# A change to a kernel

A Trainium2 kernel in raw Bass. Each change is traced through the code before it is run; then its result is given, and at the end why.

## The inputs

From the reference program:

~~~python
D_MODEL = 1024
BATCH = 1
SEQ = 512
DEPTH = 1
DEC_BATCH = 1
DEC_SEQ = 32
PAST_LEN = 128
CHUNK = 64
N_HEADS = D_MODEL // 128
HEAD_DIM = 64
V_DIM = 2 * HEAD_DIM
QK_WIDTH = N_HEADS * 2 * HEAD_DIM
V_WIDTH = N_HEADS * V_DIM
ROT_DIM = HEAD_DIM // 4
ROPE_THETA = 500000.0
ATTN_SCALE = HEAD_DIM ** -0.5
Q_BLOCK = 128
POOL_WINDOWS = (2, 4, 8, 16)
N_POOL_GROUPS = 4
POOL_WIDTH = D_MODEL // 2
POOL_GROUP_DIM = POOL_WIDTH // N_POOL_GROUPS
POOL_BUF = max(POOL_WINDOWS) - 1
N_EXPERT_GROUPS = 4
EXPERTS_PER_GROUP = 4
N_EXPERTS = N_EXPERT_GROUPS * EXPERTS_PER_GROUP
EXPERT_TOP_K = 2
EXPERT_HIDDEN = D_MODEL // 2
IN_WIDTH = POOL_WIDTH + 2 * QK_WIDTH + V_WIDTH + 2 * D_MODEL
IN_SPLITS = (POOL_WIDTH, POOL_WIDTH + QK_WIDTH, POOL_WIDTH + 2 * QK_WIDTH, POOL_WIDTH + 2 * QK_WIDTH + V_WIDTH)
RMS_EPS = 1e-6
kernel_name = 'hybrid_pool_diffattn_hiermoe_stream_step'
~~~

The reference program's inputs, by name, type and shape:

~~~text
x_prompt: float32 [1, 512, 1024]
x_sample: float32 [1, 32, 1024]
cache_k: float32 [1, 1, 128, 8, 128]
cache_v: float32 [1, 1, 128, 8, 128]
state_pool: float32 [1, 1, 15, 512]
norm_mix_g: float32 [1, 1024]
w_in: float32 [1, 1024, 5632]
b_gate: float32 [1, 2048]
lambda_q1: float32 [1, 64]
lambda_k1: float32 [1, 64]
lambda_q2: float32 [1, 64]
lambda_k2: float32 [1, 64]
subln_g: float32 [1, 128]
pool_w: float32 [1, 4, 128, 128]
pool_scale: float32 [1, 512]
w_pool_branch: float32 [1, 512, 1024]
w_attn_branch: float32 [1, 1024, 1024]
w_out: float32 [1, 1024, 1024]
norm_ffn_g: float32 [1, 1024]
w_router_group: float32 [1, 1024, 4]
b_router_group: float32 [1, 4]
w_router_expert: float32 [1, 4, 1024, 4]
b_router_expert: float32 [1, 4, 4]
w_expert_gate: float32 [1, 16, 1024, 512]
w_expert_up: float32 [1, 16, 1024, 512]
w_expert_down: float32 [1, 16, 512, 1024]
final_norm_g: float32 [1024]
~~~

## The kernel

This version passes the check below. Parts that the changes do not touch are left out, as marked.

~~~python
import math
from contextlib import ExitStack
import concourse.bass as bass
import numpy as np
from concourse import mybir
F32 = mybir.dt.float32
F32R = mybir.dt.float32r
I32 = mybir.dt.int32
ALU = mybir.AluOpType
ACT = mybir.ActivationFunctionType
AX = mybir.AxisListType
P = 128
D = 1024
KD = D // P
SEQ, DEC, PAST = 512, 32, 128
TOK = SEQ + DEC
HALF = TOK // 2
NT = 5
LAST = P - DEC
# ... lines 20 to 26 left out
EXPERTS, EG, EPG, HID = 16, 4, 4, 512
# ... lines 28 to 30 left out
TILES_PER_EXPERT = -(-TOK // P)
ROWS = TILES_PER_EXPERT * EXPERTS
# ... lines 33 to 35 left out
SLOT = 1024
RA, S, RM = 4, 4, 24
C_ID, C_COS, C_SIN, C_INV, C_TRI, C_ONE = 0, 128, 288, 448, 508, 636
C_NEGH, C_NEGA, C_IOTA, C_VAL, C_LIST, C_STEP, C_TILE, C_NONE, C_EPS, C_SLOT, C_W = (
    764, 892, 1020, 1036, 1041, 1051, 1055, 1060, 1061, 1062, 1190)
def constants():
    c = np.zeros((P, C_W), np.float32)
    c[:, C_ID:C_ID + P] = np.eye(P)
    pos = np.arange(NT * P).reshape(NT, P)
    pos[4] = np.concatenate([np.arange(SEQ - LAST, SEQ), PAST + np.arange(DEC)])
    inv = np.power(np.float32(THETA), -np.arange(0, ROT, 2, dtype=np.float32) / np.float32(ROT)).astype(np.float32)
    ang = (pos.astype(np.float32)[..., None] * inv).astype(np.float32)
    for col, f in ((C_COS, np.cos), (C_SIN, np.sin)):
# ... lines 49 to 70 left out
def build(nc, a, o):
    base0 = nc.sbuf_base
    base0 = (base0 + 63) // 64 * 64
    K = 1024
    ends = [0]
    def at(name, off, shape, dt=F32):
        n = int(np.prod(shape[1:])) * 4
        ends[0] = max(ends[0], off + n)
        return nc.alloc_sbuf_tensor_at(name, shape, dt, offset=base0 + off)
    def region(off):
        pos = [off]
# ... lines 82 to 85 left out
        take.pos = pos
        return take
    with ExitStack() as ctx:
        sem = lambda n: ctx.enter_context(nc.semaphore(n))
        wh = at("wh", 0, [P, S, SLOT], F32R)
        wl = at("wl", 16 * K, [P, S, SLOT], F32R)
        x = at("x", 32 * K, [P, NT, D])
        small = region(52 * K)
        cst = small("cst", [P, C_W])
# ... lines 95 to 100 left out
        rsx = small("rsx", [P, NT])
# ... lines 102 to 112 left out
        ydi = small("ydi", [P, ROWS], I32)
        wr = small("wr", [P, KD, EG + EXPERTS])
        rb = small("rb", [P, EG + EXPERTS])
# ... lines 116 to 118 left out
        assert small.pos[0] <= 60 * K + 384, small.pos[0]
        HR = 60 * K + 384
# ... lines 121 to 124 left out
        qkh = hr("qkh", [P, 2, TOK], F32R)
        qkl = hr("qkl", [P, 2, TOK], F32R)
# ... lines 127 to 133 left out
        assert hr.pos[0] <= 99 * K, hr.pos[0]
        r0 = region(HR)
        sq = r0("sq", [P, 2, D])
        xn = r0("xn", [P, 2, D])
        r1 = region(HR)
        dd = r1("dd", [P, NG, TOK])
        ddh = r1("ddh", [P, NG, TOK], F32R)
        ddl = r1("ddl", [P, NG, TOK], F32R)
        B1 = r1("B1", [P, NG, UW])
        sg = r1("sg", [P, 2, TOK])
# ... lines 144 to 149 stand in the diff
        xg = r3("xg", [P, 2, D])
        xh = r3("xh", [P, KD, P], F32R)
        xl = r3("xl", [P, KD, P], F32R)
        slot_hot = at("slot_hot", r3.pos[0], [P, 2, NT, P])
        hid = r3("hid", [P, HID])
        hsl = r3("hsl", [P, HID])
# ... lines 156 to 162 stand in the diff
        r4 = region(100 * K + 512)
        plh = r4("plh", [P, NG, TOK], F32R)
        pll = r4("pll", [P, NG, TOK], F32R)
        hTh = at("hTh", 119 * K, [P, KD, TOK], F32R)
        hTl = at("hTl", 136 * K, [P, KD, TOK], F32R)
        mA = at("mA", 153 * K, [P, KD, TOK])
        U = at("U", 153 * K, [P, NG, UW])
        B2 = at("B2", 162 * K, [P, NG - 1, UW])
        gB = at("gB", 170 * K, [P, KD, TOK])
        rawA = at("rawA", 187 * K, [P, RA, SLOT])
        rawM = at("rawM", 99 * K, [P, RM, SLOT])
        r5 = region(195 * K)
        h2T = r5("h2T", [P, KD, P])
        lg = r5("lg", [P, NT, EG + EXPERTS])
        ra = [r5(f"ra{i}", [P, NT, EXPERTS]) for i in range(4)]
        chosen = r5("chosen", [P, 2, NT, EXPERTS])
        pk = r5("pk", [P, 2, NT])
        pj = r5("pj", [P, 2, NT])
        ge = r5("ge", [P, 2, NT, TILES_PER_EXPERT])
        lv = r5("lv", [P, ROWS])
# ... lines 183 to 188 stand in the diff
        fsq = at("fsq", 159 * K, [P, 2, D])
        gb = at("gb", 203 * K, [P, D])
        rot = at("rot", 203 * K, [P, 4, 160])
        asq = at("asq", 203 * K + 2560, [P, 2, P])
        bsq = at("bsq", 203 * K + 3584, [P, P])
        stt = at("stt", 116 * K, [16, POOLW])
        pst = at("pst", 203 * K, [P, 2, POOLW])
        assert ends[0] + base0 <= nc.sbuf_usable_end, (ends[0], base0, nc.sbuf_usable_end)
        ps = ctx.enter_context(nc.psum_tensor("ps", [P, 8, 512], F32))
        h2d = nc.dram_tensor("h2_rows", [TOK, D], F32, kind="Internal").ap()
        yd = nc.dram_tensor("expert_rows", [2 * TOK, D], F32, kind="Internal").ap()
        cst_in, w_small, x_in = sem("cst_in"), sem("w_small"), [sem(f"x_in{t}") for t in range(NT)]
        raw_in = [sem(f"raw_in{i}") for i in range(RA)]
        raw_h = [sem(f"raw_head{i}") for i in range(RA)]
        hi_done, lo_done, mm_done = sem("hi_done"), sem("lo_done"), sem("mm_done")
# ... lines 204 to 215 left out
        an_done, at_mm, at_hi, at_lo = sem("an_done"), sem("at_mm"), sem("at_hi"), sem("at_lo")
        ab_sum, ab_hi, ab_lo, o_mm, o_ev = (sem(n) for n in (
            "ab_sum", "ab_hi", "ab_lo", "o_mm", "o_ev"))
        gb_in, h2_done, h2_mm, h2_ev, lg_mm, gd_done, ge_done, sel_done, pos_mm, hot_done, ls_mm, id_done, xg_clear = (
            sem(n) for n in ("gain_in", "h2_done", "h2_mm", "h2_ev", "lg_mm", "gd_done", "ge_done",
                             "sel_done", "pos_mm", "hot_done", "list_mm", "id_done", "xg_clear"))
        sp_go = sem("sp_go")
        m_raw = [sem(f"m_raw{i}") for i in range(RM)]
# ... lines 224 to 228 left out
        y_out = [sem(f"y_out{i}") for i in range(2)]
        Y0 = (3 * 16, 2 * 16)
# ... lines 231 to 234 left out
        id_m = cst[:, C_ID:C_ID + P]
        col = lambda t: slice(P * t, P * t + P) if t < 4 else slice(TOK - P, TOK)
# ... lines 237 to 255 left out
        O0 = AB0 + 8
        NCH = O0 + 8
        act_jobs = [j for j, (s, _, _) in enumerate(jobs) if s != "pA"]
        dve_jobs = [j for j, (s, _, _) in enumerate(jobs) if s in ("pl", "pA")]
        count = lambda js, j: sum(1 for v in js if v <= j)
        WH = 768
        def words(n):
            if n < H0:
                return 512 if n == jobs[7][2][0] else SLOT
            return WH if n < AB0 else SLOT
        def later_source(n):
            if n < O0:
                m, q = divmod(n - AB0, 2)
                return columns(a["w_attn_branch"][0], 256 * m, 4 * q)
            m, q = divmod(n - O0, 4)
            return a["w_out"][0][2 * P * q:2 * P * (q + 1), 512 * m:512 * (m + 1)].rearrange("(k p) n -> p k n", p=P)
        def head_source(h, k):
            return w_in[P * k:P * (k + 1), Q0:Q0 + 3 * D].rearrange(
                "p (s h c) -> p s h c", s=3, h=HEADS)[:, :, h, :]
        def arrival(n):
            return raw_in[n % RA], 16 * sum(1 for m in range(n + 1) if m % RA == n % RA and not H0 <= m < AB0)
        def raw_view(n, src):
            d = rawA[:, n % RA, 0:words(n)]
            return d.rearrange("p (k n) -> p k n", k=src.shape[1])
# ... lines 280 to 285 stand in the diff
            xp, xs = a["x_prompt"][0], a["x_sample"][0]
            sp.dma_start(x[:, 0, :], xp[0:P]).then_inc(x_in[0], 16)
            sp.dma_start(gb[:], a["norm_mix_g"][0].partition_broadcast(P)).then_inc(gb_in, 16)
            sp.dma_start(cst[:], a["cst"]).then_inc(cst_in, 16)
            def load(n, src):
                if n >= RA:
                    sp.wait_ge(lo_done, n - RA + 1)
                sp.dma_start(raw_view(n, src), src).then_inc(raw_in[n % RA], 16)
            for t in range(1, 4):
                sp.dma_start(x[:, t, :], xp[t * P:(t + 1) * P]).then_inc(x_in[t], 16)
            sp.dma_start(x[0:LAST, 4, :], xp[SEQ - LAST:SEQ]).then_inc(x_in[4], 16)
            sp.dma_start(x[LAST:P, 4, :], xs).then_inc(x_in[4], 16)
# ... lines 298 to 303 left out
            for i, n in enumerate(("lambda_q1", "lambda_k1", "lambda_q2", "lambda_k2")):
                sp.dma_start(lamv[:, i, :], a[n][0].partition_broadcast(P)).then_inc(w_small, 16)
            sp.dma_start(wr[:, :, 0:EG], a["w_router_group"][0].rearrange("(k p) g -> p k g", p=P)).then_inc(w_small, 16)
            for g in range(EG):
                sp.dma_start(wr[:, :, EG + EPG * g:EG + EPG * (g + 1)],
                             a["w_router_expert"][0, g].rearrange("(k p) e -> p k e", p=P)).then_inc(w_small, 16)
            sp.dma_start(rb[:, 0:EG], a["b_router_group"][0].partition_broadcast(P)).then_inc(w_small, 16)
            sp.dma_start(rb[:, EG:20], a["b_router_expert"][0].rearrange("g e -> (g e)").partition_broadcast(P)).then_inc(w_small, 16)
# ... lines 312 to 317 left out
            def load_head(n, h, q):
                sp.wait_ge(lo_done, n - RA + 1)
                sp.sem_inc(sp_go, 1)
                for k in range(2):
                    d = rawA[:, (H0 + q) % RA, 384 * k:384 * k + 384].rearrange("p (s c) -> p s c", s=3)
                    sp.dma_start(d, head_source(h, 2 * q + k)).then_inc(raw_h[(H0 + q) % RA], 16)
# ... lines 324 to 328 left out
            def head_loads(h):
                g = h - 1
                for q in range(4):
# ... lines 332 to 336 left out
                    if q == 0:
# ... lines 338 to 340 left out
                        sp.sem_inc(sp_go, 1)
                        for k in range(2):
                            sp.dma_start(ckv[:, k, :], a[("cache_k", "cache_v")[k]][0, 0, :, g + 1, :]).then_inc(ckv_in, 16)
            def head_out(g):
                sp.wait_ge(rope_done, g + 1)
                sp.sem_inc(sp_go, 1)
                for j, (dp, ds) in enumerate(((new_k, new_ks), (new_v, new_vs))):
                    c = slice(P * (j + 1), P * (j + 2))
                    sp.dma_start(dp[:, g, :].rearrange("(t p) c -> p t c", p=P), qkv[:, 0:4, c]).then_inc(kv_out, 16)
                    sp.dma_start(ds[:, g, :], qkv[LAST:P, 4, c]).then_inc(kv_out, 16)
# ... lines 351 to 357 left out
            for n in range(AB0 + 4, O0):
# ... lines 359 to 361 left out
            sp.dma_start(gb[:], a["norm_ffn_g"][0].partition_broadcast(P)).then_inc(gb_in, 16)
            def moe_load(slot, e, c):
                d = rawM[:, slot, :]
                if c < 8:
                    half, q = divmod(c, 4)
                    d = d.rearrange("p (k m n) -> p k m n", k=2, m=2)
                    for m in range(2):
                        src = moe_src[m][e, 2 * P * q:2 * P * (q + 1), 256 * half:256 * (half + 1)]
                        sp.dma_start(d[:, :, m, :], src.rearrange("(k p) n -> p k n", p=P)).then_inc(m_raw[slot], 16)
                else:
# ... lines 372 to 387 stand in the diff
                moe_load(slot, e, c)
            with sp.Fori(0, EXPERTS // 2 - 1) as ip:
                for par in range(2):
                    for c in range(12):
                        next_load(12 * par + c, 2 * ip + 2 + par, c, 24 * ip + 24 + 12 * par + c)
            for c in range(3):
                next_load(c, 0, c, 12 * EXPERTS + c)
            sp.wait_ge(id_done, 1)
            more = sp.value_load(over[0:1, 0:1], min_val=0, max_val=1)
            with sp.If(more > 0):
                with sp.Fori(1, TILES_PER_EXPERT) as j:
                    with sp.Fori(0, EXPERTS // 2) as eh:
# ... lines 400 to 402 left out
                        nxt = sp.snap((2 * eh + 2) % EXPERTS)
                        for c in range(3):
                            next_load(c, nxt, c, 192 * j + 24 * eh + 24 + c)
                for par in range(2):
                    sp.wait_ge(y_out[par], Y0[par] + 8 * ROWS)
                sp.wait_ge(m_lo, 12 * ROWS + 3)
                for c in range(3):
                    sp.wait_ge(m_raw[c], 32 * (ROWS // 2 + 1))
            for par in range(2):
                sp.wait_ge(y_out[par], Y0[par] + 8 * EXPERTS)
            sp.wait_ge(m_lo, 12 * EXPERTS + 3)
            pairs = yd.rearrange("(t k) d -> t k d", k=2)
            for t in range(4):
                sp.dma_start(fy[:, t], pairs[P * t:P * (t + 1)]).then_inc(fy_in[t], 16)
                if t == 0:
                    sp.dma_start(fy[LAST:P, 4], pairs[SEQ:TOK]).then_inc(fy_in[4], 16)
            for t in range(4):
                sp.wait_ge(f_done, t + 1)
                sp.dma_start(o["y_prompt"][0, t * P:(t + 1) * P], ob[:, t, :]).then_inc(f_out, 16)
                if t == 2:
                    sp.wait_ge(s_done, 1)
                    sp.dma_start(o["y_sample"][0], ob[LAST:P, 4, :]).then_inc(f_out, 16)
            sp.wait_ge(f_out, 16 * NT)
            sp.wait_ge(kv_out, 64 * HEADS)
            for c in range(3):
# ... lines 428 to 436 stand in the diff
                pool.sem_inc(p_go, 1)
                pool.indirect_dma_start(xg[:, par, :], None, h2d[:, :],
                                        bass.IndirectOffsetOnAxis(ap=idn[:, par:par + 1], axis=0),
                                        bounds_check=TOK - 1, oob_is_err=False).then_inc(g_in[par], 16)
            def scatter(i, par):
                pool.wait_ge(y_ev, 2 * i + 3)
                pool.sem_inc(p_go, 1)
                pool.tensor_copy(ydn[:, par:par + 1], ydi[:, bass.ds(i, 1)]).then_inc(p_ch, 1)
                pool.wait_ge(p_ch, 2 * i + 4)
                pool.sem_inc(p_go, 1)
                pool.indirect_dma_start(yd[:, :], bass.IndirectOffsetOnAxis(ap=ydn[:, par:par + 1], axis=0),
                                        yb[:, par, :], None, bounds_check=2 * TOK - 1, oob_is_err=False).then_inc(y_out[par], 16)
# ... lines 449 to 457 stand in the diff
            gather(0, 0, 1)
            gather(1, 1, 2)
            def pair(ip):
                for par in range(2):
                    i = 2 * ip + par
                    pool.wait_ge(xg_mm, i + 1)
                    pool.sem_inc(p_go, 1)
                    gather(i + 2, par, 2 * i + 3)
                    scatter(i, par)
            with pool.Fori(0, EXPERTS // 2) as ip:
                pair(ip)
            more = pool.value_load(over[0:1, 0:1], min_val=0, max_val=1)
            with pool.If(more > 0):
                with pool.Fori(EXPERTS // 2, ROWS // 2) as ip:
                    pair(ip)
            r, xt = slice(LAST, P), x[LAST:P, 4, :]
            pool.wait_ge(gb_in, 48)
            pool.wait_ge(fy_in[4], 16)
            for k in range(2):
                nc.gpsimd.tensor_scalar(fy[r, 4, k, :], fy[r, 4, k, :], wgt[r, 4, k:k + 1], None, ALU.mult).then_inc(s_ch, 1)
                pool.wait_ge(s_ch, 2 * k + 1)
                ins = nc.gpsimd.tensor_tensor(xt, fy[r, 4, k, :], xt, ALU.add)
# ... lines 480 to 484 left out
            nc.gpsimd.tensor_scalar(ob[r, 4, :], xt, rsx[r, 4:5], None, ALU.mult).then_inc(s_ch, 1)
            pool.wait_ge(s_ch, 4)
            nc.gpsimd.tensor_tensor(ob[r, 4, :], ob[r, 4, :], gb[r], ALU.mult).then_inc(s_done, 1)
        @block.scalar
        def _(act):
            def hi(n, w=None):
                if H0 <= n < AB0:
# ... lines 492 to 501 stand in the diff
                    hi(split[0])
                    split[0] += 1
            def root(rows, t, scratch, done):
                roots[0] += 1
                nc.scalar.activation(scratch, x[rows, t, :], ACT.Square, accum_out=rsx[rows, t:t + 1]).then_inc(ach, 1)
                act.wait_ge(ach, roots[0])
                nc.scalar.activation(rsx[rows, t:t + 1], rsx[rows, t:t + 1], ACT.Sqrt, scale=1.0 / D,
                                     bias=cst[rows, C_EPS:C_EPS + 1]).then_inc(done, 1)
            roots, every = [0], slice(0, P)
# ... lines 511 to 515 left out
            for t in range(NT):
# ... lines 517 to 519 left out
                nc.scalar.activation(hTh[:, :, c0:c0 + n0].rearrange("p (b k) n -> p b k n", b=2), v,
                                     ACT.Copy).then_inc(xt_hi, 1)
                split_to(t - 1)
            act.wait_ge(st_mm, 1)
            act.wait_ge(pad_done, 1)
            nc.scalar.activation(U[:, :, BUF + SEQ:US], ps[:, 2, :].rearrange("p (g n) -> p g n", g=4)[:, :, 0:BUF],
                                 ACT.Copy).then_inc(st_ev, 1)
# ... lines 527 to 529 left out
            for j, (stage, i, chunks) in enumerate(jobs):
# ... lines 531 to 538 left out
                else:
                    act.wait_ge(mm_done, chunks[-1] + 1)
                if stage == "u":
# ... lines 542 to 544 left out
                    nc.scalar.activation(U[:, 2 * i:2 * i + 2, US:UW], acc[:, :, 1, n1:HALF], ACT.Copy).then_inc(ws_act, 1)
                elif stage == "gB":
# ... lines 547 to 550 left out
                    if i == 2:
                        act.wait_ge(pool_done, 1)
                        nc.scalar.activation(ddh[:], dd[:], ACT.Copy).then_inc(dh_done, 1)
                elif stage == "last":
                    nc.scalar.activation(pst[96:P, :, :], ps[96:P, b:b + 2, :], ACT.Copy).then_inc(ws_act, 1)
# ... lines 556 to 568 left out
            def hi_head(q, n, rnd, w=WH):
# ... lines 570 to 574 left out
                act.wait_ge(mm_done, n - S + 1)
                nc.scalar.activation(wh[:, sl, 0:w], rawA[:, sl, 0:w], ACT.Copy).then_inc(hi_done, 1)
            def evacuate(h):
                for t in range(NT):
                    if t < 4:
                        act.wait_ge(acc_mm, 4 * h + t + 1)
                    else:
                        act.wait_ge(mm_done, H0 + 4 * h + 4)
# ... lines 583 to 586 left out
                    nc.scalar.activation(qkv[:, t, :], ps[:, t, 0:384], ACT.Copy).then_inc(acc_ev, 1)
            def attend(g, nxt):
# ... lines 589 to 593 left out
                nc.scalar.activation(vh[:, NT, :], ckv[:, 1, :], ACT.Copy).then_inc(vhi_done, 1)
                nxt(3)
                act.wait_ge(tr_mm, 2 * g + 1)
                nc.scalar.activation(qkh[:, :, 0:SEQ], ps[:, 5:7, :], ACT.Copy).then_inc(tr_hi, 1)
                act.wait_ge(tr_mm, 2 * g + 2)
                v = ps[:, 7, 0:2 * P].rearrange("p (m n) -> p m n", m=2)
                nc.scalar.activation(qkh[:, :, SEQ:TOK], v[:, :, LAST:P], ACT.Copy).then_inc(tr_hi, 1)
                nc.scalar.activation(ckh[:], ps[:, 7, 2 * P:3 * P], ACT.Copy).then_inc(tr_hi, 1)
                nxt(4)
                for s in range(NT + 2):
                    if s >= 2:
# ... lines 605 to 607 left out
                        nc.scalar.activation(att[:, s - 2, g, :], ps[:, 7, 0:P], ACT.Copy).then_inc(av_ev, 1)
                    if 1 <= s <= NT:
                        kb = s if s < NT else 2
                        act.wait_ge(ta_mm, NT * g + s)
                        nc.scalar.activation(ath[:, 0:kb, :], ps[:, 7, 0:kb * P].rearrange("p (k n) -> p k n", k=kb),
                                             ACT.Copy).then_inc(ath_done, 1)
# ... lines 614 to 629 left out
            split_to(H0 + 6)
# ... lines 631 to 638 left out
            head(HEADS - 1, SLOT)
            split[0] = AB0 + 3
            attend(HEADS - 1, lambda k: split_to(AB0 + 3))
            act.wait_ge(ms_done, 1)
            nc.scalar.activation(rsa[:], rsa[:], ACT.Sqrt).then_inc(rt_done, 1)
            for t in range(NT):
                act.wait_ge(at_mm, t + 1)
                b, n0, c0 = 2 * (t % 4), P if t < 4 else DEC, P * t
                v = ps[:, b:b + 2, :].rearrange("p b (k n) -> p b k n", k=4)[:, :, :, P - n0:P]
                nc.scalar.activation(hTh[:, :, c0:c0 + n0].rearrange("p (b k) n -> p b k n", b=2), v,
                                     ACT.Copy, scale=sbg[:, 0:1]).then_inc(at_hi, 1)
            for m in range(4):
                split_to(AB0 + 2 * m + 4)
                act.wait_ge(ab_sum, m + 1)
# ... lines 653 to 667 stand in the diff
                slot = 12 * par + c
                act.wait_ge(m_raw[slot], (32 if c < 8 else 16) * (rnd + 1))
                if first:
                    act.wait_ge(mm_done, NCH)
                else:
                    act.wait_ge(m_mm, n - S + 2)
                nc.scalar.activation(wh[:, c % S, :], rawM[:, slot, :], ACT.Copy).then_inc(m_hi, 1)
            def rows_hi(i, par):
                act.wait_ge(xg_mm, i + 1)
                nc.scalar.activation(xh[:].rearrange("p (b k) n -> p b k n", b=2),
                                     ps[:, 2:4, :].rearrange("p b (k n) -> p b k n", k=4), ACT.Copy).then_inc(xg_hi, 1)
            def item(ip, par):
                i = 2 * ip + par
                n0 = 24 * ip + 12 * par
# ... lines 682 to 688 left out
                for half in range(2):
# ... lines 690 to 692 left out
                    if half == 0:
                        ahead(7)
                        act.wait_ge(hid_mm, 2 * i + 1)
                        nc.scalar.activation(hh[:, 0:2, :], ps[:, 4, 0:256].rearrange("p (k n) -> p k n", k=2),
                                             ACT.Copy).then_inc(hid_hi, 1)
# ... lines 698 to 701 left out
                nc.scalar.activation(hh[:, 2:4, :], ps[:, 4, 256:512].rearrange("p (k n) -> p k n", k=2),
                                     ACT.Copy).then_inc(hid_hi, 1)
# ... lines 704 to 707 left out
                act.wait_ge(y_out[par], Y0[par] + 16 * ip)
                for b in range(2):
                    nc.scalar.activation(yb[:, par, 512 * b:512 * b + 512], ps[:, 5 + b, :], ACT.Copy).then_inc(y_ev, 1)
            for c in range(3):
                m_hi_split(c, 0, c, 0, first=True)
            act.sem_inc(y_ev, 1)
            rows_hi(0, 0)
            with act.Fori(0, EXPERTS // 2) as ip:
# ... lines 716 to 719 left out
            with act.If(more > 0):
                with act.Fori(EXPERTS // 2, ROWS // 2) as ip:
                    for par in range(2):
                        item(ip, par)
            for t in range(4):
                act.wait_ge(f_sum, t + 1)
                root(every, t, fsq[:, t % 2, :], f_rt)
                if t == 2:
                    act.wait_ge(s_sum, 1)
                    root(slice(LAST, P), 4, fsq[LAST:P, 1, :], s_rt)
        @block.vector
        def _(dve):
            V = nc.vector
            links = [0]
            def link(ins, base=0):
                links[0] += 1
                ins.then_inc(dch, 1)
                dve.wait_ge(dch, base + links[0])
# ... lines 738 to 744 stand in the diff
                while split[0] <= n:
                    lo(split[0])
                    split[0] += 1
            V.memset(U[:, :, 0:BUF], 0.0).then_inc(pad_done, 1)
            V.memset(idi[:, ROWS:ROWS + 2], 0)
            dve.wait_ge(gb_in, 16)
            def rows_lo(t):
# ... lines 752 to 756 left out
            for t in range(NT + 1):
                if t < NT:
                    dve.wait_ge(rt_done, t + 1)
                    link(V.reciprocal(rsx[:, t:t + 1], rsx[:, t:t + 1]))
                    if t >= 2:
                        dve.wait_ge(xt_mm, t - 1)
                    V.scalar_tensor_tensor(out=xn[:, t % 2, :], in0=x[:, t, :], scalar=rsx[:, t:t + 1], in1=gb[:],
                                           op0=ALU.mult, op1=ALU.mult).then_inc(xn_done, 1)
                if t:
# ... lines 766 to 768 left out
                    split_to(t - 2)
# ... lines 770 to 777 left out
            V.scalar_tensor_tensor(out=nlam[:], in0=lame[:, 1:2], scalar=-LAM_INIT, in1=lame[:, 0:1],
                                   op0=ALU.add, op1=ALU.subtract).then_inc(lam_done, 1)
# ... lines 780 to 803 left out
            for j, (stage, i, chunks) in enumerate(jobs):
# ... lines 805 to 823 left out
                if stage == "pA":
                    dve.wait_ge(ws_act, count(act_jobs, j))
                    dve.wait_ge(mm_done, chunks[-1] + 1)
                    V.tensor_tensor(mA[:, 2 * i:2 * i + 2, :].rearrange("p c (h n) -> p c h n", h=2), acc,
                                    sg[:].rearrange("p c (h n) -> p c h n", h=2), ALU.mult).then_inc(ws_dve, 1)
            def lo_head(q, n, w=WH):
                sl = (H0 + q) % S
                dve.wait_ge(hi_done, n + 1)
                V.tensor_tensor(wl[:, sl, 0:w], rawA[:, sl, 0:w], wh[:, sl, 0:w].bitcast(F32),
                                ALU.subtract).then_inc(lo_done, 1)
            per_head = 1 + 5 * NT
            def attend(g, base, nxt):
# ... lines 836 to 849 left out
                V.tensor_tensor(x2, tmp[2], tmp[3], ALU.add).then_inc(rope_done, 1)
# ... lines 851 to 855 left out
                V.tensor_tensor(qkl[:, :, 0:SEQ], ps[:, 5:7, :], qkh[:, :, 0:SEQ].bitcast(F32), ALU.subtract).then_inc(tr_lo, 1)
# ... lines 857 to 862 left out
                for s in range(NT + 2):
                    if 1 <= s <= NT:
# ... lines 865 to 872 left out
                        V.scalar_tensor_tensor(out=Am[:, 0:n], in0=E[:, t % 2, 1, 0:n], scalar=rinv[:, t % 2, 1:2],
                                               in1=E[:, t % 2, 0, 0:n], op0=ALU.mult, op1=ALU.add).then_inc(am_done, 1)
# ... lines 875 to 913 left out
            link(V.tensor_scalar(rsa[:], ssa[:], 2.0 ** -40 / P, 2.0 ** -40 * EPS, ALU.mult, ALU.add))
            link(V.tensor_scalar(fin[:], fin[:], -1.0, 1.0, ALU.mult, ALU.add))
            link(V.tensor_tensor(rsa[:], rsa[:], fin[:], ALU.mult))
            link(V.tensor_tensor(rsa[:], rsa[:], isb[:], ALU.add))
            V.tensor_scalar(fin[:], ssb[:], one, 2.0 ** -20, ALU.is_lt, ALU.mult).then_inc(ms_done, 1)
# ... lines 919 to 921 left out
            for t in range(NT + 1):
                if t < NT:
                    V.tensor_tensor(att[:, t], att[:, t], rsa[:, t, :].unsqueeze(2).broadcast_to([P, HEADS, P]),
# ... lines 925 to 930 left out
            for m in range(4):
                b = 4 * (m % 2)
                acc = ps[:, b:b + 4, 0:HALF].rearrange("p (c h) n -> p c h n", c=2)
                four = lambda r: r.rearrange("p c (h n) -> p c h n", h=2)
                split_to(AB0 + 2 * m + 4)
                dve.wait_ge(mm_done, AB0 + 2 * m + 2)
                link(V.tensor_tensor(four(gt[:]), acc, four(gB[:, 2 * m:2 * m + 2, :]), ALU.mult))
                V.tensor_tensor(mA[:, 2 * m:2 * m + 2, :], mA[:, 2 * m:2 * m + 2, :], gt[:], ALU.add).then_inc(ab_sum, 1)
# ... lines 939 to 966 stand in the diff
            def first_max(src, n, m, onehot, scratch):
                link(V.tensor_reduce(m, src, AX.X, ALU.max))
                link(V.tensor_tensor(scratch, src, bc(m, n), ALU.is_equal))
                link(V.tensor_tensor(scratch, scratch, iota[:, :, 0:n], ALU.mult))
                link(V.tensor_reduce(rt[:, 15, :], scratch, AX.X, ALU.min))
                link(V.tensor_tensor(onehot, iota[:, :, 0:n], bc(rt[:, 15, :], n), ALU.is_equal))
            gmax, m1, m2 = rt[:, 0, :], rt[:, 1, :], rt[:, 2, :]
            first_max(gl, EG, gmax, ra[0][:, :, 0:EG], ra[1][:, :, 0:EG])
            link(V.tensor_scalar(ra[0][:, :, 0:EG], ra[0][:, :, 0:EG], -NEG, NEG, ALU.mult, ALU.add))
            link(V.tensor_tensor(ra[1][:].rearrange("p t (g e) -> p t g e", g=EG), el.rearrange("p t (g e) -> p t g e", g=EG),
                                 ra[0][:, :, 0:EG].unsqueeze(3).broadcast_to([P, NT, EG, EPG]), ALU.add))
            first_max(ra[1][:], EXPERTS, m1, chosen[:, 0], ra[3][:])
            link(V.scalar_tensor_tensor(out=ra[2][:], in0=chosen[:, 0], scalar=2 * NEG, in1=ra[1][:], op0=ALU.mult, op1=ALU.add))
            first_max(ra[2][:], EXPERTS, m2, chosen[:, 1], ra[3][:])
            link(V.tensor_tensor(ra[1][:], chosen[:, 0], chosen[:, 1], ALU.add))
            V.tensor_tensor(ra[1][:], ra[1][:], bc(cst[:, C_VAL:C_VAL + NT], EXPERTS), ALU.mult).then_inc(sel_done, 1)
            V.tensor_tensor(rt[:, 8:12, :].rearrange("p g t -> p t g"), gl, bc(gmax, EG), ALU.subtract)
            V.tensor_tensor(rt[:, 12, :], m2, m1, ALU.subtract).then_inc(gd_done, 1)
            kt = lambda r, n: r.unsqueeze(3).broadcast_to([P, 2, NT, n])
            row = lambda c, n: cst[:, c:c + n].unsqueeze(1).unsqueeze(1).broadcast_to([P, 2, NT, n])
# ... lines 987 to 993 stand in the diff
            link(V.tensor_reduce(pj[:], ge[:, :, :, 0:4], AX.X, ALU.add))
            link(V.scalar_tensor_tensor(out=pk[:], in0=pj[:], scalar=float(-P), in1=pk[:], op0=ALU.mult, op1=ALU.add))
            link(V.tensor_tensor(ge[:], kt(pj[:], TILES_PER_EXPERT), row(C_TILE, TILES_PER_EXPERT), ALU.is_equal))
            for k in range(2):
                V.tensor_tensor(item_hot[:, k], ge[:, k].unsqueeze(3).broadcast_to([P, NT, TILES_PER_EXPERT, EXPERTS]),
                                oht[:, k].unsqueeze(2).broadcast_to([P, NT, TILES_PER_EXPERT, EXPERTS]), ALU.mult)
            for k in range(2):
# ... lines 1001 to 1011 stand in the diff
            link(V.tensor_scalar(rt[:, 4, :], rt[:, 12, :], 1.0, None, ALU.add))
            link(V.tensor_tensor(rt[:, 4, :], rt[:, 4, :], rt[:, 3, :], ALU.mult))
            link(V.reciprocal(rt[:, 4, :], rt[:, 4, :]))
            V.tensor_copy(wgt[:, :, 0], rt[:, 4, :])
            V.tensor_tensor(wgt[:, :, 1], rt[:, 4, :], rt[:, 12, :], ALU.mult)
            def item(ip, par):
                i = 2 * ip + par
                n0 = 24 * ip + 12 * par
                def ahead(c):
                    slot = (12 * par + c) % RM
                    dve.wait_ge(m_hi, n0 + c + 1)
                    V.tensor_tensor(wl[:, c % S, :], rawM[:, slot, :], wh[:, c % S, :].bitcast(F32),
# ... lines 1024 to 1026 left out
                for half in range(2):
                    hs = slice(256 * half, 256 * half + 256)
                    kk = slice(2 * half, 2 * half + 2)
# ... lines 1030 to 1033 left out
                    V.tensor_tensor(hl[:, kk, :], ps[:, 4, hs].rearrange("p (k n) -> p k n", k=2),
                                    hh[:, kk, :].bitcast(F32), ALU.subtract).then_inc(hid_lo, 1)
# ... lines 1036 to 1046 left out
            for c in range(3):
                dve.wait_ge(m_hi, c + 1)
                V.tensor_tensor(wl[:, c, :], rawM[:, c, :], wh[:, c, :].bitcast(F32), ALU.subtract).then_inc(m_lo, 1)
            dve.sem_inc(hid_done, 1)
# ... lines 1051 to 1059 left out
            dve.wait_ge(gb_in, 48)
            for t in range(5):
                if t < 4:
# ... lines 1063 to 1065 left out
                    V.scalar_tensor_tensor(out=x[:, t, :], in0=fy[:, t, 1, :], scalar=wgt[:, t, 1:2], in1=x[:, t, :],
                                           op0=ALU.mult, op1=ALU.add).then_inc(f_sum, 1)
# ... lines 1068 to 1073 left out
                if t == 3:
                    dve.wait_ge(s_rt, 1)
                    V.reciprocal(rsx[LAST:P, 4:5], rsx[LAST:P, 4:5]).then_inc(s_inv, 1)
        @block.tensor
        def _(pe):
            T = nc.tensor
            def three(out, sh, sl, mh_, ml_, start, stop, **kw):
                T.matmul(out, sh, mh_, start=start, stop=False, **kw)
                T.matmul(out, sh, ml_, start=False, stop=False, **kw)
                return T.matmul(out, sl, mh_, start=False, stop=stop, **kw)
# ... lines 1084 to 1099 left out
            def stationary(chunk_ids, banks, rhs_h, rhs_l, k_first, k_last):
                k = k_first
                for n in chunk_ids:
                    pe.wait_ge(lo_done, n + 1)
                    sl = n % S
                    for kk in range(4):
                        for c in range(2):
                            wc = slice(256 * kk + P * c, 256 * kk + P * (c + 1))
# ... lines 1108 to 1112 left out
                    ins.then_inc(mm_done, 1)
                return ins
            for j, (stage, i, chunks) in enumerate(jobs):
# ... lines 1116 to 1129 left out
                else:
                    pe.wait_ge(lo_done, chunks[0] + 1)
                    pe.wait_ge(dl_done, 1)
                    sl = chunks[0] % S
                    for c in range(2):
                        wc = slice(P * (2 * i + c), P * (2 * i + c + 1))
# ... lines 1136 to 1139 left out
                    if i == 1:
                        ins.then_inc(mm_done, 1)
            def project(h, j):
                n = H0 + 4 * h + j // 2
                sl, k = (H0 + j // 2) % S, j % 2
                if k == 0:
                    pe.wait_ge(lo_done, n + 1)
                wc = slice(384 * k, 384 * k + 384)
# ... lines 1148 to 1159 left out
                if k == 1:
                    ins.then_inc(mm_done, 1)
            def turn(g):
# ... lines 1163 to 1172 left out
                T.transpose(ps[:, 7, 2 * P:3 * P], ckv[:, 0, :], id_m).then_inc(tr_mm, 1)
# ... lines 1174 to 1218 left out
            def head(h):
# ... lines 1220 to 1223 left out
                for s in range(NT + 2):
                    attend_step(h - 1, s)
                    if s + 3 < KD:
# ... lines 1227 to 1233 left out
            for t in range(NT):
# ... lines 1235 to 1242 left out
                    pe.wait_ge(at_lo, 1)
                for k in range(KD):
                    ins = T.transpose(ps[:, 2 * (t % 4) + k // 4, P * (k % 4):P * (k % 4 + 1)], att[:, t, k, :], id_m)
                ins.then_inc(at_mm, 1)
            pe.wait_ge(at_lo, NT)
            for m in range(4):
# ... lines 1249 to 1297 stand in the diff
                pe.wait_ge(g_in[par], 16 * (ip + 1))
                pe.wait_ge(xg_lo, i)
                for k in range(KD):
                    ins = T.transpose(ps[:, 2 + k // 4, P * (k % 4):P * (k % 4 + 1)], xg[:, par, P * k:P * k + P], id_m)
                ins.then_inc(xg_mm, 1)
            def item(ip, par):
                i = 2 * ip + par
                n0 = 24 * ip + 12 * par
                def up(c):
                    pe.wait_ge(m_lo, n0 + c + 1)
                    for kk in range(2):
                        k = 2 * (c % 4) + kk
                        wc = slice(512 * kk, 512 * kk + 512)
                        ins = three(ps[:, c // 4, :], xh[:, k, :], xl[:, k, :], wh[:, c % S, wc], wl[:, c % S, wc],
                                    k == 0, k == KD - 1)
                    ins.then_inc(m_mm, 1)
                def turn_hidden(half):
                    pe.wait_ge(hid_done, 2 * i + half + 2)
                    for k in range(2 * half, 2 * half + 2):
                        ins = T.transpose(ps[:, 4, P * k:P * k + P], hid[:, P * k:P * k + P], id_m)
                    ins.then_inc(hid_mm, 1)
                def down(k):
                    c = 8 + k
                    pe.wait_ge(m_lo, n0 + c + 1)
                    for b in range(2):
                        wc = slice(512 * b, 512 * b + 512)
                        ins = three(ps[:, 5 + b, :], hh[:, k, :], hl[:, k, :], wh[:, c % S, wc], wl[:, c % S, wc],
# ... lines 1325 to 1342 left out
            pe.sem_inc(m_mm, 1)
# ... lines 1344 to 1378 left out
~~~

## The check

Each version is built for the chip and then run in the instruction-level simulator with its race detector on. The run must end, and the outputs must be finite and agree with the reference within bounds. A version can fail by a data race, a semaphore race, a deadlock, NaN or inf, wrong values, a read of memory that it has not written, or a refusal by the build. The simulator fills memory that was never written with NaN and refuses most reads of bytes that still belong to an earlier tile. The race detector takes semaphore waits and drains, with what follows from them, as order. Queue order serves between TensorE's matmuls and transposes, except in the row-tile case below; on another engine it does not order a compute instruction's write after an earlier compute instruction's read, whatever the distance. It also counts as data races, when nothing orders them, two engines on one PSUM bank and 32-partition quadrant, reads included; two matmuls from different row tiles of one tiling mode into one bank and quadrant; and two Pool instructions in which different Q7 cores both read or both write the same 16 partitions, the cores being counted from each operand's start partition. A wait on an engine's compute instruction covers its earlier compute instructions. Most reads of SBUF or PSUM bytes last written under another tensor's name are refused, padding included.

## Change 1, to the kernel above

~~~diff
--- before.py
+++ after.py
@@ -144,6 +144,7 @@
         r2 = region(HR)
         mh = r2("mh", [P, KD, TOK], F32R)
         ml = r2("ml", [P, KD, TOK], F32R)
+        rsq = at("rsq", r2.pos[0], [P, D])
         gt = r2("gt", [P, 2, TOK])
         assert r2.pos[0] <= 99 * K
         r3 = region(HR)
@@ -156,7 +157,6 @@
         hh = r3("hh", [P, 4, P], F32R)
         hl = r3("hl", [P, 4, P], F32R)
         yb = r3("yb", [P, 2, D])
-        rsq = r3("rsq", [P, D])
         oht = r3("oht", [P, 2, NT, EXPERTS])
         assert r3.pos[0] <= 99 * K, r3.pos[0]
         att = at("att", 99 * K, [P, NT, HEADS, P])
@@ -183,6 +183,9 @@
         lw = r5("lw", [P, ROWS])
         rt = r5("rt", [P, 16, NT])
         assert r5.pos[0] <= 203 * K, r5.pos[0]
+        woh = [at(f"woh{i}", o * K, [P, 2, SLOT], F32R) for i, o in enumerate((99, 119))]
+        wol = [at(f"wol{i}", o * K, [P, 2, SLOT], F32R) for i, o in enumerate((107, 127))]
+        hb = at("hb", 187 * K, [P, 2, D])
         item_hot = at("item_hot", 195 * K, [P, 2, NT, TILES_PER_EXPERT, EXPERTS])
         fy = at("fy", 99 * K, [P, NT, 2, D])
         ob = at("ob", 139 * K, [P, NT, D])
@@ -280,6 +283,11 @@
         new_k, new_v = o["new_k_prompt"][0, 0], o["new_v_prompt"][0, 0]
         new_ks, new_vs = o["new_k_sample"][0, 0], o["new_v_sample"][0, 0]
         moe_src = (a["w_expert_gate"][0], a["w_expert_up"][0], a["w_expert_down"][0])
+        def split_slot(n):
+            if n < O0 + S:
+                return wh[:, n % S, :], wl[:, n % S, :]
+            i, j = divmod(n - O0 - S, 2)
+            return woh[i][:, j, :], wol[i][:, j, :]
         block = ctx.enter_context(nc.Block())
         @block.sync
         def _(sp):
@@ -372,16 +380,21 @@
                     sp.dma_start(d, moe_src[2][e, P * (c - 8):P * (c - 7), :]).then_inc(m_raw[slot], 16)
             for n in range(O0, NCH):
                 load(n, later_source(n))
-                if n == O0 + 3:
-                    sp.wait_ge(ab_lo, 4)
-                for s in range(5 * (n - O0 - 3), min(5 * (n - O0 - 3) + 5, RM - 2)):
-                    if s >= 0:
-                        moe_load(s, s // 12, s % 12)
-            sp.wait_ge(lo_done, NCH)
+            sp.wait_ge(ab_lo, 4)
+            early = [4] + list(range(9, RM - 2))
+            for s in early:
+                moe_load(s, s // 12, s % 12)
+            sp.wait_ge(mm_done, NCH)
+            for s in range(9):
+                if s not in early:
+                    moe_load(s, s // 12, s % 12)
+            sp.wait_ge(h2_done, NT)
+            sp.dma_start(gb[:], a["final_norm_g"].partition_broadcast(P)).then_inc(gb_in, 16)
+            for par in range(2):
+                sp.wait_ge(y_out[par], Y0[par])
+            sp.wait_ge(h2_mm, NT)
             for s in (RM - 2, RM - 1):
                 moe_load(s, 1, s % 12)
-            sp.wait_ge(h2_done, NT)
-            sp.dma_start(gb[:], a["final_norm_g"].partition_broadcast(P)).then_inc(gb_in, 16)
             def next_load(slot, e, c, n):
                 sp.wait_ge(m_lo, n - RM + 1)
                 sp.sem_inc(sp_go, 1)
@@ -428,9 +441,6 @@
                 sp.wait_ge(m_raw[c], 32 * (EXPERTS // 2 + 1))
         @block.gpsimd
         def _(pool):
-            pool.wait_ge(o_ev, 2 * NT)
-            pool.memset(xg[:], 0.0).then_inc(xg_clear, 1)
-            pool.wait_ge(xg_clear, 1)
             def gather(i, par, copies):
                 pool.tensor_copy(idn[:, par:par + 1], idi[:, bass.ds(i, 1)]).then_inc(p_ch, 1)
                 pool.wait_ge(p_ch, copies)
@@ -449,9 +459,12 @@
             for t in range(NT):
                 pool.wait_ge(h2_done, t + 1)
                 if t < 4:
-                    pool.dma_start(h2d[t * P:(t + 1) * P], yb[:, t % 2, :]).then_inc(y_out[t % 2], 16)
+                    pool.dma_start(h2d[t * P:(t + 1) * P], hb[:, t % 2, :]).then_inc(y_out[t % 2], 16)
                 else:
-                    pool.dma_start(h2d[SEQ:TOK], yb[LAST:P, t % 2, :]).then_inc(y_out[t % 2], 16)
+                    pool.dma_start(h2d[SEQ:TOK], hb[LAST:P, t % 2, :]).then_inc(y_out[t % 2], 16)
+            pool.wait_ge(mm_done, NCH)
+            pool.memset(xg[:], 0.0).then_inc(xg_clear, 1)
+            pool.wait_ge(xg_clear, 1)
             for par in range(2):
                 pool.wait_ge(y_out[par], Y0[par])
             pool.wait_ge(id_done, 1)
@@ -492,10 +505,14 @@
                     act.wait_ge(raw_h[n % RA], 32 * ((n - H0) // 4 + 1))
                 else:
                     act.wait_ge(*arrival(n))
-                if n >= S:
+                if n >= O0 + S:
+                    act.wait_ge(at_mm, NT)
+                    if n >= O0 + S + 2:
+                        act.wait_ge(mm_done, O0)
+                elif n >= S:
                     act.wait_ge(mm_done, n - S + 1)
                 w = words(n)
-                nc.scalar.activation(wh[:, n % S, 0:w], rawA[:, n % RA, 0:w], ACT.Copy).then_inc(hi_done, 1)
+                nc.scalar.activation(split_slot(n)[0][:, 0:w], rawA[:, n % RA, 0:w], ACT.Copy).then_inc(hi_done, 1)
             split = [0]
             def split_to(n):
                 while split[0] <= n:
@@ -653,15 +670,15 @@
                 nc.scalar.activation(mh[:, 2 * m:2 * m + 2, :], mA[:, 2 * m:2 * m + 2, :], ACT.Copy).then_inc(ab_hi, 1)
             split_to(NCH - 1)
             for t in range(NT):
-                if t == 0:
-                    act.wait_ge(o_ev, 2 * NT)
+                act.wait_ge(o_ev, t + 1)
                 root(every, t, rsq[:], rt_done)
                 act.wait_ge(h2_mm, t + 1)
                 if t:
                     act.wait_ge(lg_mm, t)
-                b = 2 * (t % 2)
+                else:
+                    act.wait_ge(lo_done, NCH)
                 nc.scalar.activation(h2T[:].rearrange("p (b k) n -> p b k n", b=2),
-                                     ps[:, b:b + 2, :].rearrange("p b (k n) -> p b k n", k=4), ACT.Copy).then_inc(h2_ev, 1)
+                                     ps[:, 4:6, :].rearrange("p b (k n) -> p b k n", k=4), ACT.Copy).then_inc(h2_ev, 1)
             act.wait_ge(gd_done, 1)
             nc.scalar.activation(rt[:, 8:13, :], rt[:, 8:13, :], ACT.Exp).then_inc(ge_done, 1)
             def m_hi_split(n, par, c, rnd, first=False):
@@ -738,7 +755,8 @@
             def lo(n):
                 dve.wait_ge(hi_done, n + 1)
                 w = words(n)
-                V.tensor_tensor(wl[:, n % S, 0:w], rawA[:, n % RA, 0:w], wh[:, n % S, 0:w].bitcast(F32),
+                h, l = split_slot(n)
+                V.tensor_tensor(l[:, 0:w], rawA[:, n % RA, 0:w], h[:, 0:w].bitcast(F32),
                                 ALU.subtract).then_inc(lo_done, 1)
             split = [0]
             def split_to(n):
@@ -939,28 +957,23 @@
                 dve.wait_ge(ab_hi, m + 1)
                 V.tensor_tensor(ml[:, 2 * m:2 * m + 2, :], mA[:, 2 * m:2 * m + 2, :],
                                 mh[:, 2 * m:2 * m + 2, :].bitcast(F32), ALU.subtract).then_inc(ab_lo, 1)
-            for m in range(2):
-                split_to(min(O0 + 4 * m + 6, NCH - 1))
-                for t in range(NT):
-                    if t < 4:
-                        dve.wait_ge(o_mm, 4 * m + t + 1)
-                    else:
-                        dve.wait_ge(mm_done, O0 + 4 * m + 4)
-                    xs = x[:, t, 512 * m:512 * m + 512]
-                    V.tensor_tensor(xs, ps[:, (NT * m + t) % 8, :], xs, ALU.add).then_inc(o_ev, 1)
+            split_to(NCH - 1)
             dve.wait_ge(gb_in, 32)
-            dve.wait_ge(o_ev, 2 * NT)
             for t in range(NT):
+                dve.wait_ge(o_mm, t + 1)
+                link(V.tensor_tensor(x[:, t, :].rearrange("p (b n) -> p b n", b=2), ps[:, 2 * (t % 2):2 * (t % 2) + 2, :],
+                                     x[:, t, :].rearrange("p (b n) -> p b n", b=2), ALU.add))
+                dve.sem_inc(o_ev, 1)
                 dve.wait_ge(rt_done, NT + 2 + t)
                 link(V.reciprocal(rsx[:, t:t + 1], rsx[:, t:t + 1]))
                 if t >= 2:
                     dve.wait_ge(y_out[t % 2], 16 * (t // 2))
                     dve.wait_ge(h2_mm, t - 1)
-                V.scalar_tensor_tensor(out=yb[:, t % 2, :], in0=x[:, t, :], scalar=rsx[:, t:t + 1], in1=gb[:],
+                V.scalar_tensor_tensor(out=hb[:, t % 2, :], in0=x[:, t, :], scalar=rsx[:, t:t + 1], in1=gb[:],
                                        op0=ALU.mult, op1=ALU.mult).then_inc(h2_done, 1)
             dve.wait_ge(lg_mm, NT)
             bc = lambda r, n: r.unsqueeze(2).broadcast_to([P, NT, n])
-            link(V.tensor_tensor(lg[:], ps[:, 4, 0:NT * 20].rearrange("p (t n) -> p t n", t=NT),
+            link(V.tensor_tensor(lg[:], ps[:, 6, 0:NT * 20].rearrange("p (t n) -> p t n", t=NT),
                                  rb[:].unsqueeze(1).broadcast_to([P, NT, 20]), ALU.add))
             iota = cst[:, C_IOTA:C_IOTA + EXPERTS].unsqueeze(1).broadcast_to([P, NT, EXPERTS])
             gl, el = lg[:, :, 0:EG], lg[:, :, EG:20]
@@ -987,7 +1000,7 @@
             values = cst[:, C_LIST:C_LIST + 2 * NT].rearrange("p (k t) -> p k t", k=2)
             link(V.tensor_tensor(oht[:], chosen[:], kt(values, EXPERTS), ALU.mult))
             dve.wait_ge(pos_mm, 1)
-            pos = ps[:, 5, 0:NT * EXPERTS].rearrange("p (t e) -> p t e", t=NT).unsqueeze(1).broadcast_to([P, 2, NT, EXPERTS])
+            pos = ps[:, 7, 0:NT * EXPERTS].rearrange("p (t e) -> p t e", t=NT).unsqueeze(1).broadcast_to([P, 2, NT, EXPERTS])
             link(V.tensor_tensor(chosen[:], chosen[:], pos, ALU.mult))
             link(V.tensor_reduce(pk[:], chosen[:], AX.X, ALU.add))
             link(V.tensor_tensor(ge[:, :, :, 0:4], kt(pk[:], 4), row(C_STEP, 4), ALU.is_ge))
@@ -1001,11 +1014,11 @@
                 ins = V.tensor_tensor(slot_hot[:, k], pk[:, k].unsqueeze(2).broadcast_to([P, NT, P]),
                                       cst[:, C_SLOT:C_SLOT + P].unsqueeze(1).broadcast_to([P, NT, P]), ALU.is_equal)
                 ins.then_inc(hot_done, 1)
-            link(V.tensor_reduce(rt[:, 7, 0:1], ps[:, 5, 80:96], AX.X, ALU.max))
+            link(V.tensor_reduce(rt[:, 7, 0:1], ps[:, 7, 80:96], AX.X, ALU.max))
             V.tensor_scalar(over[:], rt[:, 7, 0:1], float(P), None, ALU.is_gt)
             dve.wait_ge(ls_mm, 1)
-            link(V.tensor_scalar(lv[:], ps[:, 6, 0:ROWS], 0.5, cst[:, C_NONE:C_NONE + 1], ALU.is_lt, ALU.mult))
-            link(V.scalar_tensor_tensor(out=ydi[:], in0=ps[:, 6, 0:ROWS], scalar=-1.0, in1=lv[:], op0=ALU.add, op1=ALU.add))
+            link(V.tensor_scalar(lv[:], ps[:, 4, 0:ROWS], 0.5, cst[:, C_NONE:C_NONE + 1], ALU.is_lt, ALU.mult))
+            link(V.scalar_tensor_tensor(out=ydi[:], in0=ps[:, 4, 0:ROWS], scalar=-1.0, in1=lv[:], op0=ALU.add, op1=ALU.add))
             V.tensor_scalar(idi[:, 0:ROWS], ydi[:], 1, None, ALU.logical_shift_right).then_inc(id_done, 1)
             dve.wait_ge(ge_done, 1)
             link(V.tensor_reduce(rt[:, 3, :], rt[:, 8:12, :].rearrange("p g t -> p t g"), AX.X, ALU.add))
@@ -1249,49 +1262,51 @@
                 if m >= 2:
                     pe.wait_ge(ab_lo, m - 1)
                 stationary([AB0 + 2 * m, AB0 + 2 * m + 1], 4 * (m % 2), hTh, hTl, 0, KD - 1)
-            pe.wait_ge(ab_lo, 4)
-            for m in range(2):
-                for q in range(4):
-                    n = O0 + 4 * m + q
-                    pe.wait_ge(lo_done, n + 1)
-                    for kk in range(2):
-                        wc = slice(512 * kk, 512 * kk + 512)
-                        for t in range(NT):
-                            if m and q == kk == 0 and t >= 3:
-                                pe.wait_ge(o_ev, t - 2)
-                            ins = three(ps[:, (NT * m + t) % 8, :], mh[:, 2 * q + kk, col(t)], ml[:, 2 * q + kk, col(t)],
-                                        wh[:, n % S, wc], wl[:, n % S, wc], q == kk == 0, q == 3 and kk == 1)
-                            if q == 3 and kk == 1 and t < 4:
-                                ins.then_inc(o_mm, 1)
-                    ins.then_inc(mm_done, 1)
             def turn_rows(t):
                 pe.wait_ge(h2_done, t + 1)
-                if t >= 2:
-                    pe.wait_ge(h2_ev, t - 1)
+                if t:
+                    pe.wait_ge(h2_ev, t)
                 for k in range(KD):
-                    ins = T.transpose(ps[:, 2 * (t % 2) + k // 4, P * (k % 4):P * (k % 4 + 1)],
-                                      yb[:, t % 2, P * k:P * k + P], id_m)
+                    ins = T.transpose(ps[:, 4 + k // 4, P * (k % 4):P * (k % 4 + 1)], hb[:, t % 2, P * k:P * k + P], id_m)
                 ins.then_inc(h2_mm, 1)
-            pe.wait_ge(o_ev, 2 * NT)
-            turn_rows(0)
-            for t in range(NT):
-                if t + 1 < NT:
-                    turn_rows(t + 1)
+            def logits(t):
                 pe.wait_ge(h2_ev, t + 1)
                 for k in range(KD):
-                    ins = T.matmul(ps[:, 4, 20 * t:20 * t + 20], h2T[:, k, :], wr[:, k, :], start=(k == 0), stop=(k == KD - 1))
+                    ins = T.matmul(ps[:, 6, 20 * t:20 * t + 20], h2T[:, k, :], wr[:, k, :], start=(k == 0), stop=(k == KD - 1))
                 ins.then_inc(lg_mm, 1)
+            for t in range(NT):
+                if t >= 2:
+                    pe.wait_ge(o_ev, t - 1)
+                    turn_rows(t - 2)
+                for m in range(2):
+                    for q in range(4):
+                        n = O0 + 4 * m + q
+                        if t == 0:
+                            pe.wait_ge(lo_done, n + 1)
+                            pe.wait_ge(ab_lo, max(3, q + 1))
+                        h, l = split_slot(n)
+                        for kk in range(2):
+                            wc = slice(512 * kk, 512 * kk + 512)
+                            ins = three(ps[:, 2 * (t % 2) + m, :], mh[:, 2 * q + kk, col(t)], ml[:, 2 * q + kk, col(t)],
+                                        h[:, wc], l[:, wc], q == kk == 0, q == 3 and kk == 1)
+                    if m == 0 and t >= 2:
+                        logits(t - 2)
+                ins.then_inc(o_mm, 1)
+            pe.sem_inc(mm_done, NCH - O0)
+            for t in (NT - 2, NT - 1):
+                turn_rows(t)
+                logits(t)
             pe.wait_ge(sel_done, 1)
             ones, tri = cst[:, C_ONE:C_ONE + P], cst[:, C_TRI:C_TRI + P]
             for t in range(NT + 1):
                 for j in range(min(t + 1, NT)):
-                    ins = T.matmul(ps[:, 5, 16 * t:16 * t + 16], tri if j == t else ones, ra[1][:, j, :],
+                    ins = T.matmul(ps[:, 7, 16 * t:16 * t + 16], tri if j == t else ones, ra[1][:, j, :],
                                    start=(j == 0), stop=(j == min(t, NT - 1)))
             ins.then_inc(pos_mm, 1)
             for k in range(2):
                 pe.wait_ge(hot_done, k + 1)
                 for t in range(NT):
-                    ins = T.matmul(ps[:, 6, 0:ROWS], slot_hot[:, k, t, :],
+                    ins = T.matmul(ps[:, 4, 0:ROWS], slot_hot[:, k, t, :],
                                    item_hot[:, k, t].rearrange("p j e -> p (j e)"), start=(k == t == 0), stop=(k == 1 and t == NT - 1))
             ins.then_inc(ls_mm, 1)
             def gathered(ip, par, i):
~~~

### Trace

1. Hunks, in order.
- `rsq` moves to `r2.pos[0]`, sharing bytes with `gt`; `oht` moves down in r3.
- New `woh`/`wol` (99–107, 107–115, 119–127, 127–135 K) and `hb` (187–195 K).
- `split_slot(n)` sends O0..O0+3 to `wh`/`wl` and O0+4..O0+7 to `woh`/`wol`.
- SP: early expert loads [4, 9..21] after `ab_lo` 4; slots 0–3 and 5–8 after `mm_done` NCH; 22 and 23 after `y_out` and `h2_mm`.
- Pool: the `xg` memset moves behind the `h2d` stores; its `o_ev` wait goes.
- ACT: new waits in `hi`; `o_ev` per tile; h2T from banks 4–5.
- DVE: two-bank residual add, `sem_inc(o_ev)`, `hb`; logits in bank 6, positions in bank 7, list in bank 4.
- PE: t-outer output projection, turns and logits interleaved, one `pe.sem_inc(mm_done, NCH - O0)`.

2. Space. HR = 61,824. `mh` and `ml` take 34,816, so `rsq` spans 96,640–100,736, below 101,376. r3 holds 32,768 before `oht`, which spans 94,592–95,232. `oht` lies in `ml`, not in `rsq`. `hb` ends at 195 K, where `h2T` begins.

3. Does `rsq` overwrite a live `gt`? The last `gt` read increments `ab_sum` to 4, and ACT waits for `ab_sum` m+1 before each `mh` copy. The bytes are free.

4. New weight slots. For O0+4 and O0+5 ACT waits `at_mm` NT, so PE's transposes of `att` (99–119 K) have finished. For O0+6 and O0+7 it also waits `mm_done` O0, so the branch matmuls have finished with `hTh` (119–136 K). DVE waits `hi_done` before writing `wol`. All eight chunks fit at once, and load O0+7 needs only `lo_done` O0+4, so the split does not wait for the projection.

5. Early expert loads. Slot 4 is 115–119 K, outside `wol[0]`. Slots 9..21 cover 135–187 K, that is `hTh`'s tail, `hTl`, `mA` and `gB`. `ab_lo` 4 follows the last `mA` read and, through `ab_sum`, the branch matmuls and the `gB` reads. No overlap with `woh`/`wol` remains.

6. `hb` lies over raw slots 0 and 1. DVE writes it after `o_mm` 1; PE at t=0 waits for every `lo_done` up to NCH, which covers the earlier raw reads. `h2T` lies over raw slots 2 and 3; ACT adds `lo_done` NCH at t=0. For t>=2 DVE waits both `y_out` and `h2_mm` before reusing `hb`.

7. PE trips and banks.
- t=0: banks 0–1, after `ab_lo` 3, which covers evacuation of branch m=2. q=3 waits `ab_lo` 4, which gives `mh` columns 6 and 7 and frees banks 4–7.
- t=1: banks 2–3.
- t=2: `o_ev` 1, turn 0 in banks 4–5, m=0 into bank 0, logits 0 in bank 6, m=1 into bank 1.
- t=3: `o_ev` 2 and turn 1, with `h2_ev` 1.
- t=4: `o_ev` 3 and turn 2. Turns 3 and 4 follow the loop.
Each output group finishes in its own bank before that bank starts another, so no interleaved start clears a partial sum.

8. Can this stall? DVE t=2 publishes `o_ev` 3, then needs `rt_done` 9. ACT must first finish t=1: `h2_mm` 2 comes at PE's t=3 start, needing `h2_done` 2 and `h2_ev` 1; `lg_mm` 1 came at t=2. All are available. ACT t=2 then lets DVE give `h2_done` 3, which PE needs at t=4. The last trip needs `o_mm` 5 and continues alike. The base count is 5 first roots plus one `rsa` root, so NT+2+t is right.

9. `dve.sem_inc(o_ev, 1)` is a separate increment, but `link` has already waited on the add's completion through `dch`. ACT's read of `x` and PE's bank reuse are ordered. The add has one PSUM input and one SBUF input, fp32, which is legal.

10. Later banks. Bank 7 is free after branch m=3. Bank 4 is reused for the list after PE's `h2_ev` 5 wait. DVE reads bank 6 after `lg_mm` 5.

11. What does `mm_done` NCH now prove? The old code put `then_inc(mm_done, 1)` on each chunk's last matmul. The new last matmul carries only `ins.then_inc(o_mm, 1)`, followed by `pe.sem_inc(mm_done, NCH - O0)` with no wait or drain between. The Trainium skill's page on PSUM states that an increment on a sequencer instruction may fire once prior engine work is dispatched, while a matmul is in flight, and is no completion signal. `mm_done` can therefore reach NCH while t=4's matmuls still read weights.

12. Pool's users of that value: `pool.wait_ge(mm_done, NCH)` guards the memset of `xg`, which overlies `mh`. Pool earlier waited `h2_done` 5, which DVE gives after `o_mm` 5, a true completion. Closed independently. ACT's first `wh` rewrite likewise follows `h2_mm` 5.

13. SP's user: after `ab_lo` 4 and unguarded early loads comes `sp.wait_ge(mm_done, NCH)`, then `moe_load(0, ...)` at 99–103 K, exactly `woh[0]` slot 0. Slots 1–3 and 5–8 overwrite the other output weights. The last matmul (t=4, m=1, q=3, kk=1) reads `woh[1][:, 1]` and `wol[1][:, 1]`, 123–127 K and 131–135 K, that is slots 6 and 8. No `o_mm` or `h2_done` wait precedes these loads; `h2_done` NT comes after them. Only the bare increment stands between.

14. Could the detector count the increment as covering earlier matmuls? The check says a wait on an engine's compute instruction covers its earlier compute instructions. If the bare increment counts as such an instruction, the access is ordered. By the skill's distinction it is not. The printed lines cannot settle this fully.

15. Ranking: the banks, slots, counts and waits otherwise close. The one exposed access is SP's expert load into `woh`/`wol` against the final output matmuls. The forecast is a data race there, with a real chance that the detector accepts the increment as order.

Verdict before the run: it fails with a data race (chance of passing: 45 in 100).

### Result

The version failed with a data race.

~~~text
RaceCondition: Single-core race (core 0)
WRITE(rawM_120) without proper synchronization with prior op READ(woh0_134) which is PE instruction #3719, but this WRITE is only synchronized with PE instructions through #3684. The current op is SDMA packets on HWDGE queue of SP (qSPDynamicHW) engines 0,1,2,3,4,5,6,7,8,9,10,11,12,13,14,15 (#202 on engine 0).
Prior Instruction I-6279 :  PE Matmult out=[dt.float32@ps_set+512:[[4096, 128], [1, 512]]] in=[dt.float32r@woh0_134_set:[[2048, 128], [1, 512]], dt.float32r@ml_97_set+416:[[4352, 128], [1, 128]]] start_tensor_calc=False stop_tensor_calc=False tile_size=(128, 128) tile_position=(0, 0) 
Current Instruction I-430 :  SP DMACopy wait:S[mm_done]>=73 out=[dt.float32@rawM_120_set:[[24576, 128], [512, 2], [1, 256]]] in=[dt.float32@in_w_expert_gate_set:[[512, 128], [65536, 2], [1, 256]]] queue=qSPDynamicHW mode=Copy oob_is_err=True cce_op=AluOpType.bypass single_packet=False ant_dge_precooked=True  update:S[m_raw0]+=16
~~~

## Trying a fix

Step 13 found it: `sp.wait_ge(mm_done, NCH)` is the message's `mm_done`>=73, I-430 writes `rawM` slot 0, and PE #3719 reads `woh0`, ordered only through #3684. The bare increment needs a PE wait on `o_mm` NT before it, which serves every `mm_done` NCH waiter.

~~~diff
--- before.py
+++ after.py
@@ -1293,4 +1293,5 @@
                         logits(t - 2)
                 ins.then_inc(o_mm, 1)
+            pe.wait_ge(o_mm, NT)
             pe.sem_inc(mm_done, NCH - O0)
             for t in (NT - 2, NT - 1):
~~~

The fifth `o_mm` increment sits on the last output matmul, so `mm_done` 73 now follows all reads of `woh` and `wol`, as `link` already does for `o_ev`. `o_mm` ends at exactly NT, and those matmuls need nothing issued later, so no stall arises. Space and counts stay the same. The remaining risk is a fault hidden behind the first one, in the overlays of `hb`, `rsq` or `oht`, whose printed waits close. Chance of passing: 84 in 100.

The patched version passed the check.

The run bears out that PE's own wait for `o_mm` 5 turns `mm_done` 73 into a true completion for SP's loads; by the code, Pool and ACT wait for the same increment. The patched version was not run on a chip. This cures the fault and keeps all of the change. It gives up an overlap: PE cannot issue turn 3's transposes while t=4's last matmuls are in flight. The run does not show whether Pool or ACT needed the wait; by step 12 both already had another completion wait.

## Why change 1 failed

The deciding rule is in the Trainium skill's PSUM page: the sequencer waits only for earlier work to be dispatched, so an increment on a sequencer instruction, with no wait or drain between, is no completion signal. Before the change each chunk's last matmul carried `then_inc(mm_done, 1)`, and the output weights lay in `wh`/`wl`, outside every expert load. A chip is exposed too: expert weights can land over output weights still to be read (not run).

The trace in hindsight. The forecast of a data race was right. Steps 11 and 13 decided it: the bare increment, then the slot loads over `woh`/`wol`.

Step 6 is false in "`h2T` lies over raw slots 2 and 3": it is 8 × 128 × 4 = 4,096 bytes, 195–199 K, slot 2 only. Step 13 is false in "reads `woh[1][:, 1]` and `wol[1][:, 1]`" for the last matmul: `return T.matmul(out, sl, mh_, ...)` takes its weights from `woh[1]` alone; `wol[1]` is read by the second of the three. Neither changes the finding.

Step 14's doubt is settled: the detector does not take the bare increment as covering the matmuls before it. In the patched version, with a wait on `o_mm` in front of it, it takes the same increment as order.

To carry over. When per-instruction increments are merged into one bare `sem_inc`, check for each waiter whether it needs earlier engine work complete and has another completion wait; otherwise the increment belongs on the last producing instruction, on a drain, or behind a wait for that instruction's completion.
